# A change to a kernel

A Trainium2 kernel in raw Bass. Each change is traced through the code before it is run; then its result is given, and at the end why.

## The inputs

From the reference program:

~~~python
D_MODEL = 1024
BATCH = 1
SEQ = 1024
DEPTH = 1
CHUNK = 64
HEAD_DIM = 64
A_Q_HEADS = 8
A_KV_HEADS = 2
A_GROUP = A_Q_HEADS // A_KV_HEADS
A_WINDOW = 128
A_BAND = A_WINDOW // CHUNK
B_HEADS = 8
B_LEFT_CHUNKS = 8
B_BAND = B_LEFT_CHUNKS + 1
B_REL_CLIP = 256
T5_BUCKETS = 32
T5_MAX_DIST = 128
D_FF = 4 * D_MODEL
EPS = 1e-6
SCALE = HEAD_DIM ** -0.5
NEG = -1e30
A_Q_W = A_Q_HEADS * HEAD_DIM
A_KV_W = A_KV_HEADS * HEAD_DIM
B_W = B_HEADS * HEAD_DIM
MIX_W = A_Q_W + B_W
IN_W = A_Q_W + 2 * A_KV_W + 3 * B_W
kernel_name = "hybrid_swa_sink_chunked_relbias_block"
_drawn_inputs = setup_inputs
def setup_inputs(seed: int = 0) -> dict:
    key = jax.random.key(seed)
    ks = jax.random.split(key, 14)
    f32 = jnp.float32
    nrm = lambda k, shp, sc: jax.random.normal(k, shp, f32) * sc
    return {
        "x": nrm(ks[0], (BATCH, SEQ, D_MODEL), 1.0),
        "w_in": nrm(ks[1], (DEPTH, D_MODEL, IN_W), D_MODEL ** -0.5),
        "b_in": nrm(ks[2], (DEPTH, IN_W), 0.02),
        "w_out": nrm(ks[3], (DEPTH, MIX_W, D_MODEL), MIX_W ** -0.5),
        "sinks": nrm(ks[4], (DEPTH, A_Q_HEADS), 0.5),
        "t5_bias": nrm(ks[5], (T5_BUCKETS, A_Q_HEADS), 0.2),
        "rel_table": nrm(ks[6], (DEPTH, 2 * B_REL_CLIP + 1, B_HEADS), 0.2),
        "g_pre_mix": 1.0 + nrm(ks[7], (DEPTH, D_MODEL), 0.05),
        "g_post_mix": 1.0 + nrm(ks[8], (DEPTH, D_MODEL), 0.05),
        "g_pre_mlp": 1.0 + nrm(ks[9], (DEPTH, D_MODEL), 0.05),
        "g_post_mlp": 1.0 + nrm(ks[10], (DEPTH, D_MODEL), 0.05),
        "w_up": nrm(ks[11], (DEPTH, D_MODEL, D_FF), D_MODEL ** -0.5),
        "w_down": nrm(ks[12], (DEPTH, D_FF, D_MODEL), D_FF ** -0.5),
    }
def setup_inputs(seed=0):
    import zlib
    import numpy as np
    out = dict(_drawn_inputs(seed))
    spreads = {}
    factors = {'sinks': 8.0}
    for name, (base, spread) in spreads.items():
        noise = np.random.default_rng([zlib.crc32(name.encode()), seed]).standard_normal(out[name].shape)
        drawn = base * np.exp(spread * noise) if base else spread * noise
        out[name] = __import__('jax').numpy.asarray(drawn.astype(out[name].dtype))
    for name, factor in factors.items():
        out[name] = (out[name] * factor).astype(out[name].dtype)
    return out
~~~

## The kernel

This version passes the check below. Parts that the changes do not touch are left out, as marked.

~~~python
import math
from contextlib import ExitStack
import numpy as np
import concourse.bass as bass
from concourse import mybir
P = 128
D = 1024
SEQ = 1024
T = SEQ // P
KT = D // P
HD = 64
FF = 4 * D
# ... lines 13 to 17 left out
FC = 256
NCH = FF // FC
FIRST_TILES = 3
FILL_TILES = 10
VW = 640
VH = VW // 2
A_STEPS = 4 * T
STEPS = 8 * T
LATE_TILE = 2 * T - 2
V_HALVES = 2 * (T - 2)
HALVES = V_HALVES + 2 * FILL_TILES
LATE = 54
# ... lines 30 to 39 left out
HALF = SEQ // 2
KH = KT // 2
# ... lines 42 to 45 left out
MADE = {cp: n + 1 for n, cp in enumerate(SEQUENCE)}
# ... lines 47 to 59 left out
A_KEYS, B_KEYS = 2, 5
# ... lines 61 to 73 left out
PARTS = ((5, 4, 6), (5, 6, 7), (5, 7, 8), (6, 4, 6), (6, 6, 8), (7, 4, 8), (4, 4, 8), (3, 4, 8))
# ... lines 75 to 82 left out
def keys_of(n):
    return min(n % T + 1, B_KEYS)
def columns_of(n):
    return (64 if place(n)[1] == 0 else 0), 3 * 64
def paired(n):
    return A_STEPS + 2 <= n < PAIRED and n % T < 4
# ... lines 89 to 104 left out
    return done + 3
def chunks_of(n):
# ... lines 107 to 117 stand in the diff
KX = KT - len(EXCHANGED)
SPLIT_WITH = ((), (1,), (2,), (3, 4), (5,), (6,), (7,), ())
# ... lines 120 to 123 left out
ROW_SQUARED = [n + 1 + max(0, k - EXCHANGED[0] + 1) for k in range(KT) for n in SQUARED[k]]
def blocks_squared(k):
# ... lines 126 to 140 stand in the diff
    by_act = chunks_of(n)[c][2]
    return (0 if by_act else len(TURNED_A)) + sum(d[2] == by_act for m in range(n) for d in chunks_of(m)) + sum(d[2] == by_act for d in chunks_of(n)[:c + 1])
def copies(n, by_act):
    return (0 if by_act else len(TURNED_A)) + sum(c[2] == by_act for m in range(n + 1) for c in chunks_of(m))
CHUNK_BANKS = chunk_banks()
# ... lines 146 to 155 left out
def build(nc, x, w_in, b_in, w_out, sinks, t5, rel, g_pre_mix, g_post_mix, g_pre_mlp, g_post_mlp,
# ... lines 157 to 159 left out
    def sb(name, kb, shape, dt=F32):
        return nc.alloc_sbuf_tensor_at(name, shape, dt, offset=base + int(kb * 1024))
    def sem(name):
        return ctx.enter_context(nc.semaphore(name))
# ... lines 164 to 170 stand in the diff
        ak_lo = sb("ak_lo", 104, [P, SEQ], F32R)
        aq_hi, aq_lo = ([sb(f"{n}{s}", at + 4 * i, [P, SEQ], F32R) for s, at in enumerate((108, 184, 192, 138.25))]
                        for i, n in enumerate(("aq_hi", "aq_lo")))
        bias_b = sb("bias_b", 116, [P, 2, 2, B_KEYS * P])
        bias_a = [sb(f"bias_a{p // 2}", at, [P, 2, 2, 3 * 64])[:, p % 2]
                  for q, at in ((0, 122), (2, 129.0625)) for p in (q, q + 1)]
# ... lines 177 to 189 stand in the diff
        w1_raw = sb("w1_raw", 64, [P, KT, FIRST_TILES * P])
# ... lines 191 to 213 left out
        def unit(name, u, shape, dt=F32):
# ... lines 215 to 253 left out
        ident = sb("ident", 206.5, [P, P])
# ... lines 255 to 260 left out
        ss1, std1, var1, ya1, rs1 = (small[:, 42 + 8 * n:50 + 8 * n] for n in range(5))
        nmax, rsum, rinv = ([small[:, at + 4 * n:at + 4 * n + 4] for at in (82, 124)] for n in range(3))
# ... lines 263 to 266 left out
        ps = ctx.enter_context(nc.psum_tensor("ps", [P, 8, 512], F32))
# ... lines 268 to 276 left out
        def load_first_weights(eng, g):
            k0, k1 = ((0, 1), (1, 3), (3, KT))[g]
            eng.dma_start(w1_raw[:, k0:k1, 0:P], w_in[AK, :, k0:k1, :]).then_inc(s_w1[g], 16)
            for hh in range(2):
# ... lines 281 to 283 left out
                else:
                    for p in range(2):
                        at = P + P * p + 64 * hh
# ... lines 287 to 290 left out
        def blocks(ap):
            return ap.rearrange("p (k n) -> p k n", n=P)
# ... lines 293 to 301 left out
        def bias_of(e):
            at = (13, 1, 3, 2, 4)[e] if e < 5 else 5 + (e - 5) // 2 + 4 * is_key(e)
# ... lines 304 to 313 left out
        def score_of(n, hh):
            if n < A_STEPS:
                c0, c1 = columns_of(n)
                return ps[:, 2 * (n // 2 % 2) + hh, n % 2 * 256:n % 2 * 256 + c1 - c0]
            w = keys_of(n) * P
            off = 512 - w // 2 if w > 512 else 512 if paired(n) and n % 2 else 0
            return two(2 * hh)[:, off:off + w]
        def first_probs(r):
            return prob_a[r % 2 if r >= AHEAD else 0]
        def turn(r):
            return r % 2 if T <= r < 2 * T else 0
        def prob_of(n, hh):
            return prob_b[:, 2 * (n % 2) + hh]
        def prob_t(n, hh):
            return probT_b[:, 2 * (n % 2) + hh]
        def chunk_copy(n, c):
            first, count, by_act = chunks_of(n)[c]
            nk = keys_of(n)
# ... lines 332 to 347 stand in the diff
        vrow = nc.dram_tensor("value_bias_row", (5, P), F32).ap()
        x1_dram = nc.dram_tensor("x1_rows", (SEQ, D), F32).ap()
        h_dram = nc.dram_tensor("h2_row_tiles", (TURNED, P, D), F32).ap()
# ... lines 351 to 361 stand in the diff
        s_sc = sem("sink_columns_ready")
# ... lines 363 to 371 left out
        s_sq = sem("squares_ready")
# ... lines 373 to 380 stand in the diff
        s_v01 = sem("first_values_done")
        s_first = sem("first_halves_done")
        s_fill = sem("fill_halves_done")
        s_vst = sem("value_halves_stored")
# ... lines 385 to 393 left out
        s_nm = sem("negmax_ready")
# ... lines 395 to 400 stand in the diff
        s_pv = sem("pv_done")
        s_mix = sem("mix_stored")
# ... lines 403 to 507 left out
        def _(sp):
            def load_x(k):
                src = x[:, k * P:(k + 1) * P].rearrange("(t p) n -> p t n", p=P)
                if k:
                    sp.dma_start(xraw[:, k], src).then_inc(s_in[k], 16)
                else:
                    sp.dma_start(xraw[:, 0, 0:4], src[:, 0:4]).then_inc(s_in[0], 16)
                    sp.dma_start(g1, g_pre_mix).then_inc(s_g1, 16)
                    sp.dma_start(xraw[:, 0, 4:8], src[:, 4:8]).then_inc(s_x0, 16)
# ... lines 517 to 524 left out
            def load_bias(p):
                s = p % 2
                for hh in range(2):
                    if p < 4:
                        sp.dma_start(bias_a[p][:, hh],
                                     bass.AP(a_rep.tensor, (p + 4 * hh) * P * LA + P - 1 + 64, [[LA - 1, P], [1, 3 * 64]])
                                     ).then_inc(s_bl[s], 16)
                    else:
                        sp.dma_start(bias_b[:, s, hh],
                                     bass.AP(b_rep.tensor, (2 * (p - 4) + hh) * P * LB + P - 1, [[LB - 1, P], [1, B_KEYS * P]])
                                     ).then_inc(s_bl[s], 16)
            def load_fill(j):
                if j == 0:
                    sp.wait_ge(s_sq, blocks_squared(KT - 1))
                else:
                    sp.wait_ge(s_fill, V_HALVES + 2 * (j - 1))
                s = j % 2
                if j < 2:
                    p = j + 2
                    for hh in range(2):
                        sp.dma_start(w_raw[s][:, :, 64 * hh:64 * hh + 64],
                                     w_in[p // 2 + 2 * hh, :, :, 64 * (p % 2):64 * (p % 2) + 64]).then_inc(s_win[s], 16)
                else:
                    sp.dma_start(w_raw[s][:], w_in[(BQ, BK)[j % 2] + j // 2 - 1]).then_inc(s_win[s], 16)
            def replicate_bias(h):
                sp.dma_start(b_rep[h], bass.AP(bdram.tensor, h * (LA + LB) + LA, [[0, P], [1, LB]])).then_inc(s_rep, 16)
            def exchange_probs(r):
# ... lines 552 to 554 left out
                sp.wait_ge(s_p, 4 * r + 4)
                sp.dma_start(p_dram[m], first_probs(r).rearrange("p h n -> p (h n)")).then_inc(s_hst, 16)
                sp.wait_ge(s_hst, 48 + 16 * (m + 1))
                rows = p_dram[m].rearrange("(c j) (h a i) -> a j h c i", c=4, a=4, i=32)
# ... lines 559 to 564 stand in the diff
                else:
                    load_x(k)
# ... lines 567 to 580 left out
            sp.dma_start(bv[:], bass.AP(vrow.tensor, 0, [[0, P], [1, VW]])).then_inc(s_bv, 16)
            sp.wait_ge(s_rowst, 32)
            sp.dma_start(a_rep, bass.AP(bdram.tensor, 0, [[LA + LB, 8], [0, P], [1, LA]])).then_inc(s_rep, 16)
            load_fill(0)
            sp.wait_ge(s_rep, 16)
# ... lines 586 to 590 left out
            load_bias(2)
            load_bias(3)
            def shift_values(g):
                first, end = ((1, 3), (3, 6), (6, T))[g]
# ... lines 595 to 602 stand in the diff
                if r == 2:
                    shift_values(1)
# ... lines 605 to 607 left out
            load_fill(1)
# ... lines 609 to 615 left out
            sp.wait_ge(s_rep, 16 + 16 * 8)
# ... lines 617 to 619 left out
            load_fill(4)
            for r in range(10, 2 * T):
                exchange_probs(r)
            load_fill(5)
# ... lines 624 to 637 stand in the diff
                    sp.dma_start(wo_raw[0:64, k], w_out[64 * k:64 * k + 64, :]).then_inc(s_in[k], 16)
# ... lines 639 to 641 left out
            sp.wait_ge(s_et, 2 * (FIRST_TILES + FILL_TILES))
            sp.dma_start(gy[:], bass.AP(g_post_mix.tensor, 0, [[0, P], [1, D]])).then_inc(s_gy, 16)
            sp.dma_start(up_raw[0][:], w_up[0]).then_inc(s_up[0], 16)
            sp.wait_ge(s_pv, STEPS)
# ... lines 646 to 700 left out
            def load_down_weights(i):
# ... lines 702 to 707 left out
                src = (w_down[c, :, 1, 0:HALF], w_down[c, :, 0, HALF:D], w_down[c, :, 1, HALF:D])[kind]
# ... lines 709 to 867 left out
        def _(act):
# ... lines 869 to 885 left out
            def value_hi(k):
                act.wait_ge(s_vs[k], 16)
                nc.scalar.activation(wv_hi[k][:], wv_raw[k][:], ACT.Copy).then_inc(s_wvhi, 1)
            def first_hi(k):
                act.wait_ge(s_w1[(k >= 1) + (k >= 3)], 80 if k else 48)
                nc.scalar.activation(w1_hi[:, k], w1_raw[:, k], ACT.Copy).then_inc(s_w1hi, 1)
            act.wait_ge(s_g1, 16)
            for k in range(KT):
# ... lines 894 to 901 left out
                else:
# ... lines 903 to 905 left out
                    nc.scalar.activation(x_hi[:, k], column(k), ACT.Copy, scale=g1[:, k:k + 1]).then_inc(s_xhi, 1)
# ... lines 907 to 910 left out
                if k == KT - 1:
# ... lines 912 to 914 left out
                    nc.scalar.activation(std1, ss1, ACT.Sqrt, bias=epsc, scale=1.0 / D).then_inc(s_std1, 1)
# ... lines 916 to 918 left out
                    last.then_inc(s_rcol, 1)
            def tile_hi(i):
# ... lines 921 to 926 left out
                nc.scalar.activation(tile_buffers(e)[0][:, h * 512:h * 512 + 512], tmp[:, i % 2], ACT.Identity,
                                     bias=bias_of(e)).then_inc(s_ehi, 1)
            value_hi(4)
            act.wait_ge(s_rowp, 1)
            nc.scalar.activation(rrow[:], two(6), ACT.Copy).then_inc(s_row, 1)
# ... lines 932 to 934 left out
            for i in range(2 * FIRST_TILES):
                tile_hi(i)
            nc.scalar.activation(spare[:, 3:4], epsc, ACT.Exp)
            def copy_chunk(n, c):
                act.wait_ge(s_pt, chunks_until(n) + c + 1)
                if n >= 4:
                    act.wait_ge(s_pv, n - 3 if n < A_STEPS else n - 1)
                dst, src = chunk_copy(n, c)
                nc.scalar.activation(dst, src, ACT.Copy).then_inc(s_pta, 1)
            def exp(n, hh):
# ... lines 945 to 958 stand in the diff
                both = rounds[0] // T == rounds[-1] // T
                for part in (rounds,) if both else ([r] for r in rounds):
                    p, t, at = 2 * (part[0] // T), part[0] % T, (part[0] + 1) % 2 * 256
                    last = nc.scalar.activation(
                        mix[:, 0, t:t + len(part), p:p + 2],
                        ps[:, 7, at:at + 256 * len(part)].rearrange("p (q k n) -> p q k n", q=len(part), k=2), ACT.Copy)
                last.then_inc(s_mix, 1)
# ... lines 966 to 972 stand in the diff
            def mix_hi(pos):
                nc.scalar.activation(blocks4(mixr_hi, pos), mix[:, :, ORDER[pos]], ACT.Copy).then_inc(s_mh, 1)
            def splits(n):
                for j in range(FILL_TILES):
                    if split_step(j) == n:
                        act.wait_ge(s_win[j % 2], 32 + 16 * (j // 2))
                        nc.scalar.activation(wf_hi[j % 2][:], w_raw[j % 2][:], ACT.Copy).then_inc(s_whi0, 1)
# ... lines 980 to 995 left out
            for n in range(2 * T, A_STEPS, 4):
# ... lines 997 to 1005 left out
                if chunks_of(n + 1):
# ... lines 1007 to 1010 left out
                splits(n + 3)
# ... lines 1012 to 1019 stand in the diff
                    tiles_hi(halves_done(n - 1))
                if n < STEPS and not (paired(n) and n % 2):
# ... lines 1022 to 1027 stand in the diff
                if paired(n) and n % 2:
                    for m in (n - 1, n):
                        if chunks_of(m)[0][2]:
                            copy_chunk(m, 0)
                if 1 <= n <= STEPS:
                    for c in range(0 if n >= LATE else 1, len(chunks_of(n - 1))):
# ... lines 1034 to 1041 left out
                if n == STEPS - 2:
                    act.wait_ge(s_mix, 16)
                    mix_hi(0)
            def group0_hi(pos):
# ... lines 1046 to 1055 left out
                nc.scalar.activation(b1_hi[:, :, j * P:(j + 1) * P], raw[:, j % 2], ACT.Copy).then_inc(s_b1hi, 1)
# ... lines 1057 to 1068 left out
            def b_hi_part(n):
                p, first, end = PARTS[n]
# ... lines 1071 to 1083 left out
            def w_hi(c, ps_):
                s = c % 2
                w = up_raw[s]
                for p in ps_:
                    if p in (1, 2, 4):
                        act.wait_ge(s_up[s], 16 * (c // 2 + 1))
                        src = {1: w[:, 0:KH, 0:P], 2: w[:, KH:KT, 0:P], 4: w[:, KH:KT, P:FC]}[p]
                    else:
                        act.wait_ge(s_wsum, sum_at(c, p))
                        src = wc_raw[s][p][:]
# ... lines 1094 to 1264 left out
        def _(dve):
# ... lines 1266 to 1281 left out
            for k in range(KT):
# ... lines 1283 to 1291 left out
                else:
# ... lines 1293 to 1300 left out
                    if k == KT - 1:
                        dve.wait_ge(s_ss1, len(EXCHANGED))
                        nc.vector.tensor_reduce(out=quarters[:], in_=parts[:].rearrange("p k c -> p c k"),
                                                axis=mybir.AxisListType.X, op=ALU.add).then_inc(s_ss1, 1)
# ... lines 1305 to 1314 left out
                elif k == KT - 1:
# ... lines 1316 to 1327 left out
                    last.then_inc(s_rcol, 1)
                    for n in range(5):
                        value_lo(n)
            def tile_scaled(i):
                e, h = half_tile(i)
                if i < 2 * FIRST_TILES:
                    dve.wait_ge(s_first, i + 1)
                    bank = 2 * e + h
                else:
                    dve.wait_ge(s_fill, V_HALVES + i - 2 * FIRST_TILES + 1)
                    bank = fill_bank(V_HALVES + i - 2 * FIRST_TILES)
# ... lines 1339 to 1343 left out
            def tile_lo(i):
# ... lines 1345 to 1352 left out
                nc.vector.scalar_tensor_tensor(out=lo[:, cols], in0=tmp[:, i % 2], scalar=bias_of(e),
# ... lines 1354 to 1361 stand in the diff
            dve.wait_ge(s_const, 192)
            nc.vector.tensor_scalar(bcol[:, 1:9], bcol[:, 1:9], -SCALE, None, ALU.mult).then_inc(s_bsc, 1)
            nc.vector.tensor_scalar(sink, sink, -1.0, None, ALU.mult).then_inc(s_sink, 1)
# ... lines 1365 to 1375 left out
            def scores_a(n):
                r = n // 2
                p, t = place(n)
                c0, c1 = columns_of(n)
# ... lines 1380 to 1383 left out
                elif n % 2 == 0:
                    dve.wait_ge(s_p, 2 * n if r < T else 4 * max(T, r - 1))
                for hh in range(2):
                    slot = 2 * (n % 2) + hh
                    if hh == 0:
                        dve.wait_ge(s_qk, n + (2 if n % 2 == 0 else 1))
                    at = 6 + 4 * turn(r) + slot
                    nc.vector.memset(spare[:, at:at + 1], 0.0)
                    nc.vector.tensor_tensor_reduce(
                        score_a[turn(r)][:, slot, c0:c1], score_of(n, hh), bias_a[p][:, hh, c0:c1], 1.0,
                        sink[:, p + 4 * hh:p + 4 * hh + 1], ALU.add, ALU.min, nmax[turn(r)][:, slot:slot + 1]
                        ).then_inc(s_nm, 1)
            def turn_a(r):
# ... lines 1397 to 1400 left out
                if r >= 2:
                    dve.wait_ge(s_pv, 2 * r - 2)
                nc.vector.transpose(probT_a[r % 2].rearrange("p h n -> p (h n)"),
                                    first_probs(r).rearrange("p h n -> p (h n)")).then_inc(s_ptd, 1)
            def normalize_a(n):
                r = n // 2
                dve.wait_ge(s_exp, 4 * r + 4)
                nc.vector.reciprocal(rinv[turn(r)], rsum[turn(r)]).then_inc(s_ri, 4)
# ... lines 1409 to 1411 left out
                elif former >= 0:
                    dve.wait_ge(s_pt, chunks_until(2 * former + 2))
                dve.wait_ge(s_ri, 4 * r + 4)
                prob = first_probs(r)
                score, scale = score_a[turn(r)], rinv[turn(r)].unsqueeze(2).to_broadcast([P, 4, P])
                if place(n)[1] == 0:
                    nc.vector.tensor_tensor(prob[:], score[:, :, 64:192], scale, ALU.mult).then_inc(s_p, 4)
                else:
                    nc.vector.tensor_tensor(prob[0:64], score[0:64, :, 0:P], scale[0:64], ALU.mult)
                    nc.vector.tensor_tensor(prob[64:P], score[64:P, :, 64:192], scale[64:P], ALU.mult).then_inc(s_p, 4)
            def scores(n):
                p, t = n // T, n % T
                c0 = first_column(n)
                c1 = B_KEYS * P
                if t == 0:
                    dve.wait_ge(s_bm, p + 1)
                if n == A_STEPS:
                    dve.wait_ge(s_p, 2 * A_STEPS)
                elif n > A_STEPS:
                    dve.wait_ge(s_pt, chunks_until(n - 1))
                for hh in range(2):
# ... lines 1433 to 1447 stand in the diff
                nc.vector.tensor_scalar(prob_of(n, hh)[:, c0:c1], prob_of(n, hh)[:, c0:c1], rinv[0][:, at:at + 1],
                                        None, ALU.mult).then_inc(s_p, 1)
            def copy_chunk(n, c):
                dve.wait_ge(s_pt, chunks_until(n) + c + 1)
                if n >= 2:
# ... lines 1453 to 1458 stand in the diff
                        copy_chunk(n, c)
# ... lines 1460 to 1523 left out
                splits(n + 3)
# ... lines 1525 to 1530 stand in the diff
                    take_low(done)
                if n >= LATE or n == A_STEPS + 2:
                    copies_of(n - 1)
                if paired(n) and n % T == 2:
                    scores(n + 1)
                if n < STEPS and not (paired(n) and n % 2):
                    for hh in range(2):
                        normalize(n, hh)
                if n < LATE and n != A_STEPS + 2 and not paired(n - 1):
                    copies_of(n - 1)
                if paired(n) and n % T == 0:
                    scores(n + 1)
                if paired(n) and n % 2 == 0:
                    for hh in range(2):
                        normalize(n + 1, hh)
                if paired(n) and n % 2:
# ... lines 1547 to 1601 left out
            def b_lo_part(n):
                p, first, end = PARTS[n]
# ... lines 1604 to 1612 left out
            def w_lo(c, ps_):
                s = c % 2
                w = up_raw[s]
                for p in ps_:
                    src = {1: w[:, 0:KH, 0:P], 2: w[:, KH:KT, 0:P], 4: w[:, KH:KT, P:FC]}[p] if p in (1, 2, 4) else wc_raw[s][p][:]
# ... lines 1618 to 1912 left out
        def _(pe):
# ... lines 1914 to 2018 left out
            def scores_a(n):
# ... lines 2020 to 2024 left out
                if n >= 4 and n % 2 == 0:
                    pe.wait_ge(s_nm, 2 * n - 4)
# ... lines 2027 to 2034 left out
            def transposes_a(n):
                if n // 2 in TURNED_A:
                    return
                bank, former = CHUNK_BANKS[n + 1, 0]
                if former is not None:
                    pe.wait_ge(s_pta, copied(*former))
                pe.wait_ge(s_p, 2 * n + 4)
                for hh in range(2):
                    for i in range(2):
                        at = (2 * hh + i) * P
                        last = pe.transpose(ps[:, bank, at:at + P], first_probs(n // 2)[:, 2 * i + hh], ident[:])
                last.then_inc(s_pt, 1)
            def weigh_a(n):
# ... lines 2048 to 2052 left out
                if r < T:
                    pe.wait_ge(s_vst, 2 * t + 2)
                    if t:
                        pe.wait_ge(s_tab, 32 if t < 3 else 64 if t < 6 else 96)
# ... lines 2057 to 2068 stand in the diff
                p, t = n // T, n % T
                nk = keys_of(n)
                first = (t + 1 - nk) * P
                if t == 0:
# ... lines 2073 to 2078 stand in the diff
                width = nk * P // parts
                for c in range(parts):
                    keys = slice(first + c * width, first + (c + 1) * width)
                    for i, (q, k) in enumerate(((qh, kh), (qh, kl), (ql, kh))):
                        for hh in range(2):
                            rows = slice(64 * hh, 64 * hh + 64)
# ... lines 2085 to 2087 left out
            def transposes(n, c):
                start, count, by_act = chunks_of(n)[c]
                nk = keys_of(n)
                bank, former = CHUNK_BANKS[n, c]
                c0 = first_column(n)
                if former is None:
                    if bank == 4:
# ... lines 2095 to 2106 stand in the diff
                nk = keys_of(n)
# ... lines 2108 to 2121 stand in the diff
                for blk in range(2):
                    pe.matmul(ps[:, blk, :], mixr_hi[:, 1, k], wo_hi[:, k, blk * 512:blk * 512 + 512],
                              start=(k == 0), stop=False)
            for n in range(0, A_STEPS, 4):
# ... lines 2126 to 2131 left out
                first, end = filled(n - 1), filled(n + 3)
                for m in range(first, end):
                    if n and m == first + 2:
                        transposes_a(n - 2)
                    if m == first + (14 if n < 12 else 7):
                        transposes_a(n)
# ... lines 2138 to 2146 stand in the diff
                    scores(n + 1)
                if n == A_STEPS:
                    weigh_a(n - 6)
                    weigh_a(n - 4)
                    for m in range(first, end):
                        if m == first + 3:
# ... lines 2153 to 2155 left out
                if n == A_STEPS + 1:
                    weigh_a(n - 3)
                if paired(n) and n % 2:
                    for c in range(len(chunks_of(n - 1))):
                        transposes(n - 1, c)
# ... lines 2161 to 2179 stand in the diff
                    first_out(0)
                    first_out(1)
            first_out(2)
            weigh(STEPS - 1)
# ... lines 2184 to 2251 left out
            def product(c, p, between=None):
                s = c % 2
                pe.wait_ge(s_wlo[s], weights_at(c, p))
                at = MADE[c, p] - 1
# ... lines 2256 to 2382 left out
~~~

## The check

Each version is built for the chip and then run in the instruction-level simulator with its race detector on. The run must end, and the outputs must be finite and agree with the reference within bounds. A version can fail by a data race, a semaphore race, a deadlock, NaN or inf, wrong values, a read of memory that it has not written, or a refusal by the build. The simulator fills memory that was never written with NaN and refuses most reads of bytes that still belong to an earlier tile. The race detector takes semaphore waits and drains, with what follows from them, as order. Queue order serves between TensorE's matmuls and transposes, except in the row-tile case below; on another engine it does not order a compute instruction's write after an earlier compute instruction's read, whatever the distance. It also counts as data races, when nothing orders them, two engines on one PSUM bank and 32-partition quadrant, reads included; two matmuls from different row tiles of one tiling mode into one bank and quadrant; and two Pool instructions in which different Q7 cores both read or both write the same 16 partitions, the cores being counted from each operand's start partition. A wait on an engine's compute instruction covers its earlier compute instructions. Most reads of SBUF or PSUM bytes last written under another tensor's name are refused, padding included.

## Change 1, to the kernel above

~~~diff
--- before.py
+++ after.py
@@ -107,11 +107,25 @@
     nk = keys_of(n)
     if n < A_STEPS:
         return [(0, 4, True)] if n % 2 and n // 2 not in TURNED_A else []
-    if paired(n) and nk <= 2:
-        return [(0, 2 * nk, nk == 1)]
+    if turned_b(n):
+        return [(nk, nk, True)] if nk < B_KEYS else [(nk, 4, True), (nk + 4, 1, False)]
     if nk < B_KEYS:
         return [(0, nk, True), (nk, nk, False)]
     return [(0, 4, True), (4, 4, True), (8, 2, n >= LATE - 1)]
+TURNED_B = range(A_STEPS + 2, LATE - 2)
+def turned_b(n):
+    return n in TURNED_B
+def turns_until(n):
+    return min(max(n - TURNED_B[0], 0), len(TURNED_B))
+def weigh_bank(n):
+    return 5 if n // 4 in (9, 11) else 7
+def weighed_in(n):
+    if n < A_STEPS + 3 or n < LATE and n % 2 == 0:
+        return ()
+    if n < LATE:
+        return {A_STEPS + 3: (n - 3, n - 2), A_STEPS + 5: (n - 3,)}.get(n, (n - 4, n - 3))
+    return {LATE: (n - 3,), LATE + 1: (n - 3, n - 2)}.get(n, (n - 2,))
+MIX_STORES = {A_STEPS + 8: 8, A_STEPS + 12: 9, A_STEPS + 16: 10, A_STEPS + 20: 11, LATE + 1: 12, LATE + 4: 13, LATE + 8: 14, LATE + 12: 15}
 def fill_bank(m):
     return 4 + m % 2 if m < SINGLE else 4
 EXCHANGED = (4, 5, 6, 7)
@@ -126,15 +140,21 @@
     return rows_squared(k) + k - EXCHANGED[0] + 1
 def chunks_until(n):
     return sum(len(chunks_of(m)) for m in range(n))
+def chunk_column(n, c):
+    if not turned_b(n):
+        return 0
+    return 384 if c else P if n % T == 1 else 0
 def chunk_banks():
     banks, last = {}, {}
     for n in range(STEPS):
         for c in range(len(chunks_of(n))):
             if n >= LATE - 1:
                 bank = (6, 4, 5)[(len(banks) + A_STEPS // 2) % 3]
+            elif turned_b(n):
+                bank = (6, 1)[c]
             else:
-                bank = 6 if n < A_STEPS else 5 if paired(n) and n % T == 1 else (6, 5, 6)[c]
-            banks[n, c] = bank, last.get(bank)
+                bank = 6 if n < A_STEPS else (6, 5, 6)[c]
+            banks[n, c] = bank, last.get(bank) if chunk_column(n, c) != P else None
             last[bank] = n, c
     return banks
 def copied(n, c):
@@ -164,7 +184,7 @@
     with ctx:
         x_hi = sb("x_hi", 0, [P, KT, SEQ], F32R)
         x_lo = sb("x_lo", 32, [P, KT, SEQ], F32R)
-        v_tok = sb("v_tok", 64, [P, T, VW])
+        v_tok = sb("v_tok", 64, [P, VW // 64, T, 64])
         q_hi, q_lo, k_hi, k_lo = ([sb(f"{n}{s}", 84 + 16 * s + 4 * i, [P, SEQ], F32R) for s in range(2)]
                                   for i, n in enumerate(("bq_hi", "bq_lo", "bk_hi", "bk_lo")))
         ak_hi = sb("ak_hi", 100, [P, SEQ], F32R)
@@ -177,13 +197,14 @@
         score_a = [sb(f"score_a{n}", at, [P, 4, 3 * 64 + 1]) for n, at in enumerate((126.03125, 122))]
         prob_a = [sb(f"prob_a{n}", at, [P, 4, P]) for n, at in enumerate((132.0625, 204))]
         probT_a = [sb(f"probT_a{n}", at, [P, 4, P]) for n, at in enumerate((134.0625, 136.0625))]
-        v_odd = (sb("v_odd0", 125.03125, [P, 2, P]), sb("v_odd1", 166.25, [P, 3, P]), sb("v_odd2", 121, [P, 2, P]))
+        v_odd = (sb("v_odd0", 125.03125, [P, 2, 2, 64]), sb("v_odd1", 166.25, [P, 2, 3, 64]), sb("v_odd2", 121, [P, 2, 2, 64]))
         prob_b = sb("prob_b", 126.0625, [P, 4, B_KEYS * P])
         probT_b = sb("probT_b", 136.0625, [P, 4, B_KEYS * P])
         tmp = sb("tmp", 146.25, [P, 2, 512])
         w_raw, wf_lo, wf_hi = ([sb(f"{n}{s}", 150.25 + 8 * s + at, [P, KT, P], dt) for s in range(2)]
                                for n, at, dt in (("w_raw", 0, F32), ("wf_lo", 0, F32R), ("wf_hi", 4, F32R)))
         mix = sb("mix", 168, [P, 2, T, 4, P])
+        turn_in = [sb(f"turn_in{n}", at, [P, B_KEYS * P]) for n, at in enumerate((64, 204))]
         rrow = sb("rrow", 200, [P, SEQ])
         bv = sb("bv", 204, [P, VW])
         xraw = sb("xraw", 168, [P, KX, T, P])
@@ -332,16 +353,33 @@
             if n < A_STEPS:
                 return probT_a[n // 2 % 2].rearrange("p h n -> p (h n)"), ps[:, CHUNK_BANKS[n, c][0], :]
             heads = probT_b[:, 2 * (n % 2):2 * (n % 2) + 2]
-            out = ps[:, CHUNK_BANKS[n, c][0], 0:count * P]
+            at = chunk_column(n, c)
+            out = ps[:, CHUNK_BANKS[n, c][0], at:at + count * P]
+            if turned_b(n):
+                return heads[:, 1, first % nk * P:(first % nk + count) * P], out
             if nk == B_KEYS:
                 return heads.rearrange("p h n -> p (h n)")[:, first * P:(first + count) * P], out
             nh = count // nk
             return heads[:, first // nk:first // nk + nh, 0:nk * P], out.rearrange("p (h n) -> p h n", h=nh)
         def odd_values(t):
             g = (t >= 3) + (t >= 6)
-            return v_odd[g][:, t - (1, 3, 6)[g]]
+            return v_odd[g][:, :, t - (1, 3, 6)[g]]
         def first_column(n):
             return (B_KEYS - keys_of(n)) * P
+        def exchanged(n):
+            return s_pld[n % 2], pld0[n % 2] + 64 * (-(-turns_until(n + 1) // 2))
+        def sent_probs(n):
+            return prob_of(n, 0)[:, 0:keys_of(n) * P]
+        def quarters_first(ap):
+            return ap.rearrange("p (a k i) -> p k a i", a=4, i=32)
+        def key_blocks(ap):
+            return ap.rearrange("p (k a i) -> p k a i", a=4, i=32)
+        def weighed_probs(n, hh, k):
+            if hh == 0 and turned_b(n):
+                return prob_t(n, hh)[:, 0:keys_of(n) * P].rearrange("p (c k j) -> p k c j", c=4, j=32)[:, k]
+            return prob_t(n, hh)[:, k * P:(k + 1) * P]
+        def probs_made(n, hh):
+            return 2 * n + hh + 1 - turns_until(n + 1)
         bdram = nc.dram_tensor("bias_rows", (8, LA + LB), F32).ap()
         a_rep = nc.dram_tensor("bias_a_rep", (8, P, LA), F32).ap()
         b_rep = nc.dram_tensor("bias_b_rep", (8, P, LB), F32).ap()
@@ -351,11 +389,11 @@
         p_dram = nc.dram_tensor("prob_round_tiles", (len(TURNED_A), P, 4 * P), F32).ap()
         s_const = sem("const_landed")
         s_g1 = sem("g1_landed")
-        s_tab = sem("value_halves_landed")
+        s_tab = sem("value_halves_landed_then_even_probs_exchanged")
         s_rows = sem("bias_rows_ready")
         s_rowst = sem("bias_rows_stored")
         s_bv = sem("value_biases_turned_stored_then_landed")
-        s_rep = sem("bias_rows_replicated")
+        s_rep = sem("bias_rows_replicated_then_odd_probs_exchanged")
         s_id = sem("ones_ident_cleared_then_sel_ready")
         s_bsc = sem("query_biases_scaled")
         s_sink = sem("sink_ready")
@@ -373,8 +411,8 @@
         s_ss1 = sem("block_squares_reduced_parts_added_quarters_added_then_sumsq_ready")
         s_std1 = sem("std1_ready")
         s_ch1 = sem("rstd1_step")
-        s_rcol = sem("rstd_columns_ready")
-        s_rowp = sem("rstd_rows_ready")
+        s_rcol = sem("rstd_columns_ready_then_probs_turned")
+        s_rowp = sem("rstd_rows_then_exchanged_probs_ready")
         s_row = sem("rstd_rows_copied")
         s_wvhi = sem("value_weights_hi_ready")
         s_wvlo = sem("value_weights_lo_ready")
@@ -395,6 +433,9 @@
         s_exp = sem("exp_ready")
         s_ri = sem("rowsum_inverted")
         s_p = sem("probs_ready")
+        s_pb, pb0 = s_rowp, 1
+        s_tb, tb0 = s_rcol, 2
+        s_pld, pld0 = (s_tab, s_rep), (96, 144)
         s_pt = sem("probs_transposed")
         s_pta = sem("probsT_by_act")
         s_ptd = sem("probsT_by_dve")
@@ -559,6 +600,18 @@
                 for a in range(4):
                     sp.dma_start(first_probs(r)[32 * a:32 * a + 32].rearrange("j h (c i) -> j h c i", c=4), rows[a]
                                  ).then_inc(s_hb[m % 2], 16)
+            def exchange_step(n):
+                if not turned_b(n):
+                    return
+                m = keys_of(n) * 32
+                sp.wait_ge(s_pb, pb0 + turns_until(n + 1))
+                if n < TURNED_B[2]:
+                    sp.wait_ge(s_pv, A_STEPS)
+                else:
+                    sp.wait_ge(s_tb, tb0 + turns_until(n - 1))
+                for a in range(4):
+                    sp.dma_start(turn_in[n % 2][32 * a:32 * a + 32, 0:4 * m].rearrange("j (c m) -> j c m", c=4),
+                                 sent_probs(n)[:, a * m:a * m + m]).then_inc(s_pld[n % 2], 16)
             for k in range(KT):
                 if k in EXCHANGED:
                     load_x_blocks(k)
@@ -595,8 +648,8 @@
                 sp.wait_ge(s_vst, 2 * end - 1)
                 if g:
                     sp.wait_ge(s_tab, 32 * g)
-                sp.dma_start(v_odd[g][0:64], v_tok[64:P, first - 1:end - 1, 0:P]).then_inc(s_tab, 16)
-                sp.dma_start(v_odd[g][64:P], v_tok[0:64, first:end, 0:P]).then_inc(s_tab, 16)
+                sp.dma_start(v_odd[g][0:64], v_tok[64:P, 0:2, first - 1:end - 1]).then_inc(s_tab, 16)
+                sp.dma_start(v_odd[g][64:P], v_tok[0:64, 0:2, first:end]).then_inc(s_tab, 16)
             shift_values(0)
             for r in range(4):
                 exchange_probs(r)
@@ -624,14 +677,13 @@
             sp.wait_ge(s_nm, 8 * T)
             sp.wait_ge(s_pv, A_STEPS)
             load_bias(5)
-            load_fill(6)
-            load_fill(7)
-            sp.wait_ge(s_nm, 10 * T)
-            load_bias(6)
-            load_fill(8)
-            load_fill(9)
-            sp.wait_ge(s_nm, 12 * T)
-            load_bias(7)
+            for n in range(A_STEPS + 1, LATE):
+                exchange_step(n)
+                if n % T == T - 1:
+                    sp.wait_ge(s_nm, 2 * n + 2)
+                    load_bias(n // T + 2)
+                elif n % 4 == 1 and n // 4 - 2 < FILL_TILES:
+                    load_fill(n // 4 - 2)
             sp.wait_ge(s_fill, HALVES)
             for k in range(KT):
                 if k < 4:
@@ -945,14 +997,22 @@
                 act.wait_ge(s_nm, 2 * n + hh + 1)
                 slot = 2 * (n % 2) + hh
                 if n < A_STEPS:
-                    buf, c0 = score_a[turn(n // 2)], columns_of(n)[0]
+                    src = dst = score_a[turn(n // 2)][:, slot, columns_of(n)[0]:]
                     act.wait_ge(s_sc, n // 2 + 1)
-                else:
-                    buf, c0 = prob_b, first_column(n)
+                elif hh == 0 and turned_b(n):
+                    src, dst = key_blocks(score_of(n, 0)), quarters_first(sent_probs(n))
+                    if turned_b(n - 2):
+                        act.wait_ge(*exchanged(n - 2))
+                else:
+                    src = dst = prob_of(n, hh)[:, first_column(n):]
                 if n >= 2:
                     act.wait_ge(s_ri, 2 * (n - 2) + hh + 1)
-                nc.scalar.activation(buf[:, slot, c0:], buf[:, slot, c0:], ACT.Exp, bias=nmax[turn(n // 2)][:, slot:slot + 1],
+                nc.scalar.activation(dst, src, ACT.Exp, bias=nmax[turn(n // 2)][:, slot:slot + 1],
                                      scale=-1.0, accum_out=rsum[turn(n // 2)][:, slot:slot + 1]).then_inc(s_exp, 1)
+            def normalize(n):
+                at = 2 * (n % 2)
+                act.wait_ge(s_ri, 2 * n + 1)
+                nc.scalar.activation(sent_probs(n), sent_probs(n), ACT.Copy, scale=rinv[0][:, at:at + 1]).then_inc(s_pb, 1)
             def store_first_mix(n):
                 rounds = [r for r in (n // 2 - 3, n // 2 - 2) if 0 <= r < 2 * T]
                 act.wait_ge(s_pv, 2 * rounds[-1] + 2)
@@ -966,7 +1026,8 @@
             def store_mix(g):
                 act.wait_ge(s_pv, 4 * g + 4)
                 t = 4 * (g % 2)
-                nc.scalar.activation(mix[:, 1, t:t + 4, g // 2 - 4], blocks(ps[:, 7, :]), ACT.Copy).then_inc(s_mix, 1)
+                nc.scalar.activation(mix[:, 1, t:t + 4, g // 2 - 4], blocks(ps[:, weigh_bank(4 * g), :]), ACT.Copy
+                                     ).then_inc(s_mix, 1)
             def wo_high(k):
                 act.wait_ge(s_in[k], (64 if k in EXCHANGED else 16) + (32 if k < 4 else 16))
                 nc.scalar.activation(wo_hi[:, k], wo_raw[:, k], ACT.Copy).then_inc(s_wohi, 1)
@@ -1012,8 +1073,8 @@
             for n in range(A_STEPS, STEPS + 3):
                 if n == A_STEPS + 2:
                     store_first_mix(n + 2)
-                elif n % 4 == 2:
-                    store_mix((n - 6) // 4)
+                elif n in MIX_STORES:
+                    store_mix(MIX_STORES[n])
                 if A_STEPS < n < LATE and not paired(n - 1):
                     copy_chunk(n - 1, 0)
                 if n == LATE:
@@ -1022,6 +1083,8 @@
                     for m in (n, n + 1) if paired(n) else (n,):
                         for hh in range(2):
                             exp(m, hh)
+                        if turned_b(m):
+                            normalize(m)
                 if n == A_STEPS:
                     copy_chunk(n - 1, 0)
                     store_first_mix(n)
@@ -1354,8 +1417,10 @@
                                                in1=hi[:, cols].bitcast(F32), op0=ALU.add, op1=ALU.subtract).then_inc(s_elo, 1)
             def values(t, b, bank):
                 cols = slice(b * VH, b * VH + VH)
-                nc.vector.scalar_tensor_tensor(out=v_tok[:, t, cols], in0=ps[:, bank, 0:VH], scalar=rs1[:, t:t + 1],
-                                               in1=bv[:, cols], op0=ALU.mult, op1=ALU.add).then_inc(s_vst, 1)
+                units = VH // 64
+                nc.vector.scalar_tensor_tensor(out=v_tok[:, b * units:b * units + units, t],
+                                               in0=ps[:, bank, 0:VH].rearrange("p (u n) -> p u n", n=64), scalar=rs1[:, t:t + 1],
+                                               in1=bv[:, cols].rearrange("p (u n) -> p u n", n=64), op0=ALU.mult, op1=ALU.add).then_inc(s_vst, 1)
             dve.wait_ge(s_row, 1)
             tile_scaled(0)
             tile_scaled(1)
@@ -1433,15 +1498,22 @@
                     slot = 2 * (n % 2) + hh
                     if hh == 0:
                         dve.wait_ge(s_qk, n + 1)
+                        if turned_b(n - 2) and not turned_b(n):
+                            dve.wait_ge(*exchanged(n - 2))
                     nc.vector.memset(spare[:, 4 * (n % 2) + hh:4 * (n % 2) + hh + 1], 0.0)
                     nc.vector.tensor_tensor_reduce(
-                        prob_b[:, slot, c0:c1], score_of(n, hh), bias_b[:, p % 2, hh, c0:c1], 1.0, 3.0e38, ALU.add, ALU.min,
+                        score_of(n, hh) if hh == 0 and turned_b(n) else prob_of(n, hh)[:, c0:c1], score_of(n, hh), bias_b[:, p % 2, hh, c0:c1], 1.0, 3.0e38, ALU.add, ALU.min,
                         nmax[0][:, slot:slot + 1]).then_inc(s_nm, 1)
             def normalize(n, hh):
                 at = 2 * (n % 2) + hh
                 dve.wait_ge(s_exp, 2 * n + hh + 1)
-                dve.wait_ge(s_p, 2 * (n - 2) + hh + 1)
+                if hh == 0 and turned_b(n - 2):
+                    dve.wait_ge(s_pb, pb0 + turns_until(n - 1))
+                else:
+                    dve.wait_ge(s_p, 2 * (n - 2) + hh + 1 if n < A_STEPS + 2 else probs_made(n - 2, hh))
                 nc.vector.reciprocal(rinv[0][:, at:at + 1], rsum[0][:, at:at + 1]).then_inc(s_ri, 1)
+                if hh == 0 and turned_b(n):
+                    return
                 c0 = first_column(n)
                 c1 = B_KEYS * P
                 dve.wait_ge(s_ri, 2 * n + hh + 1)
@@ -1453,6 +1525,11 @@
                     dve.wait_ge(s_pv, n - 1)
                 dst, src = chunk_copy(n, c)
                 nc.vector.tensor_copy(dst, src).then_inc(s_ptd, 1)
+            def turn_probs(n):
+                dve.wait_ge(*exchanged(n))
+                dve.wait_ge(s_pv, n - 1)
+                cols = slice(0, keys_of(n) * P)
+                nc.vector.transpose(prob_t(n, 0)[:, cols], turn_in[n % 2][:, cols]).then_inc(s_tb, 1)
             def copies_of(n):
                 for c in range(len(chunks_of(n))):
                     if not chunks_of(n)[c][2]:
@@ -1525,6 +1602,8 @@
             for n in range(A_STEPS, STEPS + 1):
                 done = halves_done(n - 1)
                 take(done)
+                if turned_b(n - 2):
+                    turn_probs(n - 2)
                 if n < STEPS and not (paired(n) and n % 2):
                     scores(n)
                 if n == LATE:
@@ -2057,12 +2136,12 @@
                 if r % 2:
                     pe.wait_ge(s_mix, (r + 1) // 2)
                 for half in range(2):
-                    values = odd_values(t) if t and half == 0 else v_tok[:, t]
                     for hh in range(2):
                         heads = slice(hh, 4, 2) if r in TURNED_A else slice(2 * hh, 2 * hh + 2)
                         cols = slice(64 * hh, 64 * hh + 64)
+                        values = odd_values(t)[:, hh] if t and half == 0 else v_tok[:, hh, t]
                         out_ = ps[cols, 7, :].rearrange("p (q i n) -> p q i n", q=2, i=2)[:, (r + 1) % 2, :, 64 * half:64 * half + 64]
-                        last = pe.matmul(out_, values[:, cols], probT_a[r % 2][:, heads, 64 * half:64 * half + 64],
+                        last = pe.matmul(out_, values, probT_a[r % 2][:, heads, 64 * half:64 * half + 64],
                                          start=True, stop=True)
                 last.then_inc(s_pv, 2)
             def scores(n):
@@ -2073,6 +2152,8 @@
                     pe.wait_ge(s_elo, (14, 18, 22, 26)[p - 4])
                 if not (paired(n) and n % 2):
                     pe.wait_ge(s_nm, 2 * n)
+                    if turned_b(n - 1):
+                        pe.wait_ge(s_exp, 2 * n - 1)
                 qh, ql, kh, kl = pair_operands(n)
                 tok = slice(t * P, (t + 1) * P)
                 parts = 2 if nk * P > 512 else 1
@@ -2095,12 +2176,15 @@
                         pe.wait_ge(s_et, 2 * (FIRST_TILES + FILL_TILES))
                     elif bank == 5:
                         pe.wait_ge(s_et, scaled_when(SINGLE - 2))
+                elif (n, c) == (TURNED_B[-1] + 1, 1):
+                    pe.wait_ge(s_mix, 13)
                 else:
                     pe.wait_ge(s_pta if chunks_of(former[0])[former[1]][2] else s_ptd, copied(*former))
-                pe.wait_ge(s_p, 2 * n + (start + count - 1) // nk + 1)
+                pe.wait_ge(s_p, probs_made(n, (start + count - 1) // nk))
                 for i in range(count):
                     hh, k = (start + i) // nk, (start + i) % nk
-                    last = pe.transpose(ps[:, bank, i * P:(i + 1) * P], prob_of(n, hh)[:, c0 + k * P:c0 + (k + 1) * P], ident[:])
+                    at = chunk_column(n, c) + i * P
+                    last = pe.transpose(ps[:, bank, at:at + P], prob_of(n, hh)[:, c0 + k * P:c0 + (k + 1) * P], ident[:])
                 last.then_inc(s_pt, 1)
             def weigh(n):
                 p, t = n // T, n % T
@@ -2108,14 +2192,17 @@
                 pe.wait_ge(s_pta, copies(n, True))
                 if copies(n, False):
                     pe.wait_ge(s_ptd, copies(n, False))
+                if turned_b(n):
+                    pe.wait_ge(s_tb, tb0 + turns_until(n + 1))
                 if n % 4 == 0:
-                    pe.wait_ge(s_mix, n // 4 + 1)
-                at = P + P * (p - 4)
+                    pe.wait_ge(s_mix, n // 4 + (n // 4 in (8, 13, 14, 15)))
                 for k in range(nk):
                     for hh in range(2):
-                        last = pe.matmul(ps[64 * hh:64 * hh + 64, 7, (t % 4) * P:(t % 4) * P + P],
-                                         v_tok[:, t + 1 - nk + k, at + 64 * hh:at + 64 * hh + 64],
-                                         prob_t(n, hh)[:, k * P:(k + 1) * P], start=(k == 0), stop=(k == nk - 1))
+                        out_ = ps[64 * hh:64 * hh + 64, weigh_bank(n), (t % 4) * P:(t % 4) * P + P]
+                        if hh == 0 and turned_b(n):
+                            out_ = out_.rearrange("p (j c) -> p c j", c=4)
+                        last = pe.matmul(out_, v_tok[:, 2 + 2 * (p - 4) + hh, t + 1 - nk + k],
+                                         weighed_probs(n, hh, k), start=(k == 0), stop=(k == nk - 1))
                 last.then_inc(s_pv, 1)
             def first_out(k):
                 pe.wait_ge(s_wohi, k + 1)
@@ -2138,9 +2225,9 @@
                     fill(m)
             for n in range(A_STEPS, STEPS + 1):
                 first, end = min(filled(n - 1), 8 * HALVES), filled(min(n, STEPS - 1))
-                if A_STEPS + 2 < n < LATE and n % 2:
-                    weigh(n - 3)
-                    weigh(n - 2)
+                if n < LATE:
+                    for m in weighed_in(n):
+                        weigh(m)
                 if n < STEPS and not (paired(n) and n % 2):
                     scores(n)
                 if paired(n) and n % 2 == 0:
@@ -2161,19 +2248,19 @@
                     if n % T == 1:
                         transposes(n, 0)
                 elif not paired(n - 1):
-                    transposes(n - 1, 0)
-                    transposes(n - 1, 1)
+                    for c in range(min(2, len(chunks_of(n - 1)))):
+                        transposes(n - 1, c)
                 for m in range(first, end):
-                    if m == first + 2 and n % T == 3:
+                    if m == first + 3 and n % T == 3:
                         transposes(n, 0)
-                        transposes(n, 1)
                     elif m == first + 2 and len(chunks_of(n - 1)) == 3:
                         transposes(n - 1, 2)
                     fill(m)
                 if first + 2 >= end and len(chunks_of(n - 1)) == 3:
                     transposes(n - 1, 2)
                 if n >= LATE:
-                    weigh(n - 2)
+                    for m in weighed_in(n):
+                        weigh(m)
                 if n == STEPS - 1:
                     pe.wait_ge(s_nm, 2 * STEPS)
                     pe.wait_ge(s_mh, 1)
~~~

### Trace

1. The diff, in order.
- `chunks_of`: steps 34 to 51 (`TURNED_B = range(34, 52)`) transpose only head 1 on TensorE; new `turns_until`, `weigh_bank`, `weighed_in`, `MIX_STORES`.
- `chunk_column`, `chunk_banks`: turned chunks go to banks 6 and 1, columns 0, 128 or 384.
- `v_tok` becomes [P, 10, 8, 64], `v_odd` is reshaped; new `turn_in` at 64 and 204 KiB.
- Views `sent_probs`, `quarters_first`, `key_blocks`, `weighed_probs`; counts `exchanged`, `probs_made`.
- Aliases: `s_pb = s_rowp` (base 1), `s_tb = s_rcol` (base 2), `s_pld = (s_tab, s_rep)` (bases 96, 144).
- SP: `exchange_step`, loads interleaved.
- ACT: `exp` from PSUM, `normalize`, `store_mix` bank and schedule.
- DVE: `values`, `scores` in place in PSUM, `normalize`, `turn_probs`.
- PE: `weigh_a`, `scores`, `transposes`, `weigh`, loop order.

2. Bases. `shift_values` runs three times with two DMAs: 96. `s_rep`: 16 + 8·16 = 144, as in `sp.wait_ge(s_rep, 16 + 16 * 8)`. `s_rcol` has two printed increments (ACT, DVE): 2. `s_rowp` is awaited at 1. `exchanged(34)` = 96 + 64·ceil(1/2) = 160; `exchanged(35)` = 144 + 64 = 208; `exchanged(36)` = 96 + 128 = 224. Four DMAs of 16 per step give these. The next batch on one semaphore waits `s_tb >= tb0 + turns_until(n - 1)`, which is turn n−2, itself behind the wait on the earlier batch; no mixing of increments. `probs_made(34, 1)` = 70 − 1 = 69 and DVE's `s_p` goes 68 → 69; `probs_made(52, 0)` = 105 − 18 = 87 = 68 + 18 + 1.

3. Layout. `quarters_first` and `key_blocks` are both `"p (a k i) -> p k a i", a=4, i=32`. Does `exp` permute the columns? With one pattern on both sides, element (k, a, i) is read at a·nk·32 + k·32 + i and written at the same offset: `sent_probs` keeps the natural key order.

4. What the exchange needs. DMA a takes `sent_probs(n)[:, a * m:a * m + m]`, m = 32·nk, into partitions 32a.., viewed (j, c, m): `turn_in`[32a + j, c·m + mm] = sent[q = 4j + c, a·m + mm]. The 32×32 transpose gives `prob_t`[32a + i, c·m + 32k + j] = sent[4j + c, a·m + 32k + i]. `weighed_probs` picks k as (c, j), and the output view `(j c) -> c j` restores q = 4j + c. The matmul contracts partition 32a + i against `v_tok[:, ..., t + 1 - nk + k]`, key 128k + 32a + i of the window. So sent column (a·nk + k)·32 + i must hold key (4k + a)·32 + i. It holds key (a·nk + k)·32 + i. For n = 34, nk = 3: a = 1, k = 0 carries key 96 + i against value row 32 + i. For n = 36, nk = 5: key 160 + i against row 32 + i. For nk = 4, a = 1, k = 0: key 128 + i against row 32 + i. Only nk = 1 (n = 40, 48) agrees. Head 0 of sixteen steps weighs the wrong value rows; row sums are unaffected, so values stay finite. This is certain on any schedule, and shows only at the final comparison.

5. `turn_in0` at 64 KiB, 640·4 = 2560 bytes, overlaps `v_tok`. Units are 8·64·4 = 2048 bytes each: units 0 and 1 span 64 to 68 KiB, so `turn_in0` covers unit 0 and a quarter of unit 1. Those are read by `shift_values` and `weigh_a` only; `weigh` reads units `2 + 2 * (p - 4) + hh` ≥ 2. The first writes wait `sp.wait_ge(s_pv, A_STEPS)`, 32, which covers every `weigh_a`. `turn_in1` at 204 to 206.5 KiB ends at `ident` and overlies `prob_a[1]` and `bv`, whose readers precede the A weighs by `weigh_a`'s waits on `s_ptd` or `s_pta` and on `s_vst`. DMA writes columns 0:4m = nk·128, exactly what `turn_probs` reads.

6. `prob_b` slot of head 0. `exp(n, 0)` writes after `act.wait_ge(*exchanged(n - 2))`; DVE at n = 52, 53 does the same wait. For n = 34, 35 the earlier readers are transposes of 32, 33: DVE `scores(n)` waits `s_pt >= chunks_until(n - 1)`, covering n−2, and `exp` waits `s_nm`. ACT `normalize` follows `s_ri >= 2n + 1`, behind `s_exp`. DVE's reciprocal overwrites `rinv` only after `s_pb` of n−2.

7. Score banks. Head 0 now stays in PSUM (banks 0, 1) until `exp`. PE `scores(n)` adds `s_exp >= 2n − 1`, which is `exp(n − 1, 0)`. In a pair, say 34 and 35, head 0 uses bank 0 and bank 1 (offset 512), so DVE on 35 and ACT on 34 differ. For nk = 5, `off` = 192, columns 192 to 832: bank 1 columns 0 to 320; DVE's hh = 1 works in banks 2, 3 meanwhile. Chunk (n, 1) goes to bank 1 column 384: PE waits `s_p` of head 1, behind `s_exp >= 2n + 2`, so ACT has left. The DVE copy of it is issued in iteration n+1 after `scores(n + 1)` and both `normalize`, hence after `exp(n + 1, ·)` and after PE's scores n+1, which `s_qk` covers; but PE issues transposes(n, 1) after `scores(n + 1)`, while, where step n+1 has five keys too, DVE `scores(n + 1)` and ACT `exp(n + 1, 0)` use bank 1.

8. Is that transpose ordered against them? In iteration n of PE, for n−1 = 36: `scores(37)`, then `transposes(36, 0)`, `transposes(36, 1)`. Waits: `s_pta` for chunk (35, 0), `s_p` for step 36 head 1, `s_ptd` of the former bank-1 chunk (none at 36). DVE `scores(37)` waits `s_pt >= chunks_until(36)`, chunks up to step 35 only, and `s_qk >= 38`. The lines 1085 to 1087 that carry the `s_qk` increment are left out; scores end before the transposes in PE order. So DVE reads and writes bank 1 columns 0 to 320 for step 37 head 0, all partitions, while PE writes bank 1 column 384, with no wait from either side on the other. The Trainium skill, "PSUM — Partial Sum Buffer", states that different columns of one bank and quadrant still collide. However `range(min(2, len(chunks_of(n - 1))))` does issue c = 1 there, and no printed line closes it.

9. Correction check on step 8: the left-out range is kernel lines 2085 to 2087, inside PE `scores`; they precede the transposes and cannot hold a wait on DVE's `scores(37)`, which needs them finished. `two` is also unprinted; `off = 512 - w // 2` implies a span of banks 0 and 1. The conflict stands on the printed lines.

10. Remaining. `load_fill` indices: n = 33, 37, 41, 45 give 6 to 9; `load_bias` at 39, 47 gives 6, 7. Weighs: 35 → 32, 33; 37 → 34; 39 → 35, 36; up to 53 → 49, 50; 54 → 51; 55 → 52, 53; all once. `turn_probs(34)` at DVE 36 waits `s_pv >= 33`, issued at PE 35; `turn_probs(36)` at 38 needs weigh 34, PE 37: no cycle. Bank 5 as weigh bank against fills rests on `SINGLE`, left out.

11. Weighing. The wrong key order is certain but appears only at the end. The bank 1 conflict at step 37 is unordered by any semaphore and is met earlier, in mid-run; the forecast is a data race, with wrong values behind it should an unseen definition close the conflict.

Verdict before the run: it fails with a data race (chance of passing: 3 in 100).

### Result

The version failed with a data race.

~~~text
PsumBankConflict: PSUM bank conflict (core 0): DVE READ(ps) and the earlier PE WRITE(ps) both use PSUM bank 1, partitions 0-31, and nothing orders them: the earlier instruction is PE instruction #1209 and engine DVE is only synchronized with PE instructions through #1204.
Prior Instruction I-8516 :  PE Matmult wait:S[probs_ready]>=71 out=[dt.float32@ps_set+896:[[4096, 128], [1, 128]]] in=[dt.float32@ident_339_set:[[128, 128], [1, 128]], dt.float32@prob_b_84_set+1152:[[2560, 128], [1, 128]]] start_tensor_calc=True stop_tensor_calc=True is_transpose=True tile_size=(128, 128) tile_position=(0, 0)  update:S[probs_transposed]++1
Current Instruction I-4638 : DVE TENSOR_TENSOR_REDUCE_ADD_MIN out=[dt.float32@ps_set+192:[[4096, 128], [1, 640]], dt.float32@small_341_set+84:[[160, 128], [1, 1]]] in=[dt.float32@ps_set+192:[[4096, 128], [1, 640]], dt.float32@bias_b_70_set:[[2560, 128], [1, 640]], 300000000000000000000000000000000000000, 1] isa_opcode=174 verify=True op_name=TENSOR_TENSOR_REDUCE_ADD_MIN rd1_en=True subdim=0 shape=CustomDveShape.TTSS imm2=0.0 row=1 perf_max=0 stateful=False 
~~~

## Trying a fix

Step 8 found it. I-8516 is the transpose of chunk (36, 1), `s_p` 71, at `ps+896`, bank 1 column 384; I-4638 is DVE `scores(37)`. The same missing order affects the copy against later PE `scores`, and bank 6 in steps 40 and 48.

~~~diff
--- before.py
+++ after.py
@@ -989,5 +989,5 @@
             nc.scalar.activation(spare[:, 3:4], epsc, ACT.Exp)
             def copy_chunk(n, c):
-                act.wait_ge(s_pt, chunks_until(n) + c + 1)
+                act.wait_ge(s_pt, chunks_until(n) + c + 1 + (turned_b(n) and paired(n) and n % T == 0))
                 if n >= 4:
                     act.wait_ge(s_pv, n - 3 if n < A_STEPS else n - 1)
@@ -1494,5 +1494,5 @@
                     dve.wait_ge(s_p, 2 * A_STEPS)
                 elif n > A_STEPS:
-                    dve.wait_ge(s_pt, chunks_until(n - 1))
+                    dve.wait_ge(s_pt, chunks_until(n if turned_b(n - 1) and keys_of(n - 1) == B_KEYS else n - 1))
                 for hh in range(2):
                     slot = 2 * (n % 2) + hh
@@ -2155,4 +2155,6 @@
                     if turned_b(n - 1):
                         pe.wait_ge(s_exp, 2 * n - 1)
+                    if turned_b(n - 2) and keys_of(n - 2) == B_KEYS:
+                        pe.wait_ge(s_ptd, copied(n - 2, 1))
                 qh, ql, kh, kl = pair_operands(n)
                 tok = slice(t * P, (t + 1) * P)
~~~

DVE now scores a step after the bank 1 transpose, PE writes the next scores after that chunk's copy, and in steps 40 and 48 ACT reads bank 6 after both transposes of the pair. Every awaited instruction needs only earlier steps' work, and the five-key test spares steps such as 35, so no cycle appears. No space or semaphore count changes. Fills and weighs in bank 5 rest on the left-out `SINGLE`, and a further hidden conflict there is the main risk. Chance of passing: 75 in 100.

The patched version passed the check.

The patched version passed, so the added waits close the reported conflict without a deadlock; it was not run on a chip. They cure the fault and keep bank 1, but give up the overlap of each turned five-key step's last transpose with the next DVE scores, even at step 40, whose head 0 uses bank 0. No hunk was tested alone, so the run does not show that the first and third were needed. "needs only earlier steps' work" is false: ACT's copy for step 40 awaits step 41's transpose.

## Why change 1 failed

Two engines on one PSUM bank and quadrant collide even at disjoint columns, as the message and the Trainium skill, "PSUM — Partial Sum Buffer", have it. A chip raises `PSUM_COLLISION` and reads wrong data if the two overlap in time (not run). Before the change `(6, 5, 6)[c]` kept these chunks outside the score banks, so no order against the next step's scores was needed.

The trace in hindsight. Step 8 decided it, with the reported pair. Step 3 is false: "are both `"p (a k i) -> p k a i"`"; `key_blocks` is `"p (k a i) -> p k a i"`, so `exp` does permute. Step 4 follows it: for n = 34, a = 1, k = 0 "carries key 96 + i"; column 96 + i holds key 32 + i, matching value row 32 + i. Step 11's "wrong key order is certain" is false: with the two printed views, sent column (a·nk + k)·32 + i holds key (4k + a)·32 + i, which is the order that step 4 asks for. The patched version passed with both views unchanged. Step 8's "1085 to 1087" was corrected in step 9. Steps 7 and 9 leaned on unprinted `PAIRED` and `two`; the message confirms the span 192 to 832. Step 10's doubt on bank 5 led to no failure in the patched version.

To carry over. When a change moves a TensorE output into spare columns of a PSUM bank and quadrant that another engine uses, find the wait or chain of waits that orders the two in each direction; free columns do not separate them. Compare similar `rearrange` patterns letter by letter before calling a layout wrong.
